# A change to a kernel

A Trainium2 kernel in Tile for eight cores. Each change is traced through the code before it is run; then its result is given, and at the end why.

## The inputs

From the reference program:

~~~python
D_MODEL = 1024
BATCH = 1
SEQ = 512
DEPTH = 2
N_A = DEPTH // 2
N_B = DEPTH - N_A
MIX_W = D_MODEL
MEM_W = D_MODEL
IN_W = MIX_W + MEM_W
POOL_WINDOWS = (2, 4, 8, 16)
N_POOL = len(POOL_WINDOWS)
POOL_C = MIX_W // N_POOL
DIFF_HEADS = 4
DIFF_HD = 128
DIFF_VD = 2 * DIFF_HD
Q_BLOCK = 128
SUBLN_EPS = 1e-5
ROPE_THETA = 500000.0
ROT_DIM = DIFF_HD // 4
N_MEM = 256
MEM_HEADS = 4
MEM_HD = MEM_W // MEM_HEADS
D_FF = ((8 * D_MODEL // 3 + 255) // 256) * 256
NORM_EPS = 1e-6
kernel_name = "yoco_pool_diffattn_memory_block"
_drawn_inputs = setup_float32
def setup_float32(seed: int = 0) -> dict:
    key = jax.random.key(0)
    ks = jax.random.split(key, 24)
    f32 = jnp.float32
    def nrm(k, shape, fan_in):
        return jax.random.normal(k, shape, f32) * (fan_in ** -0.5)
    def gain(k, shape):
        return 1.0 + 0.02 * jax.random.normal(k, shape, f32)
    return {
        "x": jax.random.normal(ks[0], (BATCH, SEQ, D_MODEL), f32),
        "mem": jax.random.normal(ks[1], (BATCH, N_MEM, D_MODEL), f32),
        "w_in": nrm(ks[2], (DEPTH, D_MODEL, IN_W), D_MODEL),
        "w_out": nrm(ks[3], (DEPTH, IN_W, D_MODEL), IN_W),
        "g_mix": gain(ks[4], (DEPTH, D_MODEL)),
        "g_ffn": gain(ks[5], (DEPTH, D_MODEL)),
        "w_gate": nrm(ks[6], (DEPTH, D_MODEL, D_FF), D_MODEL),
        "w_up": nrm(ks[7], (DEPTH, D_MODEL, D_FF), D_MODEL),
        "w_down": nrm(ks[8], (DEPTH, D_FF, D_MODEL), D_FF),
        "g_mem": gain(ks[9], (DEPTH, D_MODEL)),
        "w_mem_kv": nrm(ks[10], (DEPTH, D_MODEL, 2 * MEM_W), D_MODEL),
        "pool_w": nrm(ks[11], (N_A, N_POOL, POOL_C, POOL_C), POOL_C),
        "pool_scale": 1.0 + 0.1 * jax.random.normal(ks[12], (N_A, MIX_W), f32),
        "g_kv": gain(ks[13], (D_MODEL,)),
        "w_kv": nrm(ks[14], (D_MODEL, DIFF_HEADS * 2 * DIFF_HD + DIFF_HEADS * DIFF_VD), D_MODEL),
        "lam_q1": 0.1 * jax.random.normal(ks[15], (N_B, DIFF_HD), f32),
        "lam_k1": 0.1 * jax.random.normal(ks[16], (N_B, DIFF_HD), f32),
        "lam_q2": 0.1 * jax.random.normal(ks[17], (N_B, DIFF_HD), f32),
        "lam_k2": 0.1 * jax.random.normal(ks[18], (N_B, DIFF_HD), f32),
        "g_subln": gain(ks[19], (N_B, DIFF_VD)),
        "g_final": gain(ks[20], (D_MODEL,)),
    }
def setup_float32(seed=0):
    import zlib
    import numpy as np
    out = dict(_drawn_inputs(seed))
    spreads = {}
    factors = {'g_mix': 3.506,
     'g_ffn': 2.816,
     'g_mem': 8.0,
     'g_kv': 4.97,
     'g_subln': 8.0,
     'g_final': 2.945}
    for name, (base, spread) in spreads.items():
        noise = np.random.default_rng([zlib.crc32(name.encode()), seed]).standard_normal(out[name].shape)
        drawn = base * np.exp(spread * noise) if base else spread * noise
        out[name] = __import__('jax').numpy.asarray(drawn.astype(out[name].dtype))
    for name, factor in factors.items():
        out[name] = (out[name] * factor).astype(out[name].dtype)
    return out
def setup_inputs():
    return {k: jnp.asarray(v).astype(jnp.bfloat16) for k, v in setup_float32(0).items()}
~~~

## The kernel

This version passes the check below. Parts that the changes do not touch are left out, as marked.

~~~python
import math
import ml_dtypes
import numpy as np
import concourse.bass as bass
from concourse import mybir
BF = mybir.dt.bfloat16
F32 = mybir.dt.float32
HF = mybir.dt.float16
ACTF = mybir.ActivationFunctionType
OP = mybir.AluOpType
AX = mybir.AxisListType
GROUPS = [list(range(8))]
EIGHT = ("core_a", "core_b", "hbm")
FOUR = ("core_a", "core_b")
NEG = -1.0e30
LAM_INIT = 0.8 - 0.6 * math.exp(-0.3)
FT = ((0, 128), (128, 128), (256, 96))
def input_shard_spec():
    return {
        "w_gate": (None, None, EIGHT),
        "w_up": (None, None, EIGHT),
        "w_down": (None, EIGHT, None),
        "pool_w": (None, FOUR, None, None),
        "pool_scale": (None, FOUR),
    }
def _const_shared():
# ... lines 27 to 32 left out
    for r in range(8):
        for p in range(16):
            c[r * 16 + p, 128 + (r % 2) * 16 + p] = 1.0
            c[r * 16 + p, 160 + p] = 1.0
            for ch in range(4):
                for q in range(2):
                    c[r * 16 + p, 336 + (ch * 2 + q) * 128 + ch * 32 + q * 16 + p] = 1.0
    return c.astype(ml_dtypes.bfloat16)
def _const_quad():
    i = np.arange(128)
    return (((i[:, None] % 32) == (i[None, :] % 32)) / 1024.0).astype(np.float32)
def _const_core():
    out = np.zeros((8, 128, 768), np.float32)
    for pid in range(8):
        g, s = pid // 2, pid % 2
        w = 2 ** (g + 1)
        i = np.arange(128)[:, None]
        t = np.arange(128)[None, :]
        eye = (i == t).astype(np.float32)
        band = ((i <= t) & (i > t - w)).astype(np.float32)
        pd = band / w - eye
        pf = band / np.minimum(t + 1, w) - eye
        po = (i - 128 > t - w).astype(np.float32) / w
        out[pid, :, 0:128] = pf if s == 0 else pd
        out[pid, :, 128:256] = pd
        if s == 1:
            out[pid, 0:16, 256:384] = po[112:128]
        out[pid, 16:32, 384:512] = po[112:128]
        k = np.arange(256)[None, :]
        out[pid, :, 512:768] = np.where(k <= s * 128 + i, 0.0, NEG)
    return out.astype(ml_dtypes.bfloat16)
# ... lines 64 to 77 left out
def kernel(tc, ins, outs):
    nc = tc.nc
    out = outs[0]
    V, A, P, PE, SP = nc.vector, nc.scalar, nc.gpsimd, nc.tensor, nc.sync
# ... lines 82 to 84 left out
    d_shared = nc.inline_tensor(_const_shared(), name="c_shared")
    d_quad = nc.inline_tensor(_const_quad(), name="c_quad")
    d_core = nc.inline_tensor(_const_core(), name="c_core")
    d_rope = nc.inline_tensor(_const_rope(), name="c_rope")
    SYNC = mybir.DependencyInfo(mybir.DependencyClass.Sync, mybir.DependencyReason.DATA)
    ET = mybir.EngineType
    with tc.sbuf_pool(name="wts", bufs=1) as wp, tc.sbuf_pool(name="work", bufs=2) as kp, tc.psum_pool(
        name="ps", bufs=1
    ) as pp, tc.manual_schedule(engines={ET.PE, ET.Activation, ET.DVE, ET.Pool, ET.SP}):
# ... lines 94 to 96 left out
        def W(shape, dt, name):
            return cur["pool"].tile(shape, dt, name=name)
        def S1(shape, dt, name):
            return sp.tile(shape, dt, name=name)
        def mm(shape, name, dt=F32):
            return pp.tile(shape, dt, name=name, tag="mm", bufs=6)
        def hp(shape, name, dt=F32):
            return pp.tile(shape, dt, name=name, tag="hp", bufs=2)
        def gate(dma, after):
            if after is not None:
                tc.add_manual_dep(dma.ins, after.ins.name, SYNC, reason="pace bulk load")
        def kpd(ap):
            return ap.rearrange("(k p) d -> p k d", p=128)
        def bc(ap, n):
            return ap.unsqueeze(2).to_broadcast([ap.shape[0], ap.shape[1], n])
        def cols(t, src, j, after=None):
            gate(SP.dma_start(out=t[:, :, j * 256:(j + 1) * 256], in_=kpd(src[:, bass.ds(grp * 256 + j * 1024, 256)])), after)
        def rows(t, src, j, after=None):
            gate(SP.dma_start(out=t[:, 2 * j:2 * j + 2, :], in_=kpd(src[bass.ds(grp * 256 + j * 1024, 256), :])), after)
        x, mem = ins["x"], ins["mem"]
# ... lines 117 to 119 left out
        cs = W([128, 1360], BF, "cs")
        A.dma_start(out=cs[:, 0:336], in_=d_shared[:, 0:336])
# ... lines 122 to 127 left out
        vecs2 = W([28, 128], BF, "vecs2")
        for r0, nm in ((0, "g_mix"), (16, "g_mem")):
            SP.dma_start(out=vecs[r0:r0 + 16, :], in_=ins[nm][:, :].rearrange("l (k p) -> (l k) p", p=128))
        x_raw = S1([128, 2, 1024], BF, "x_raw")
# ... lines 132 to 134 left out
        w_in0 = S1([128, 8, 512], BF, "w_in0")
        cols(w_mkv0, ins["w_mem_kv"][0], 0)
        xh_raw = S1([32, 1024], BF, "xh_raw")
# ... lines 138 to 146 left out
        cc_t = W([128, 768], BF, "cc_t")
        SP.dma_start(out=cc_t[:], in_=d_core[bass.ds(pid, 1), :, :].rearrange("a p f -> (a p) f"))
        w_pool = S1([128, 2, 256], BF, "w_pool")
        SP.dma_start(out=w_pool[:], in_=kpd(ins["pool_w"][0, 0]))
        w_out0 = S1([128, 4, 1024], BF, "w_out0")
# ... lines 152 to 156 left out
        def ffn_tiles(l):
            return [W([128, 8, 352], BF, f"wg{l}"), W([128, 8, 352], BF, f"wu{l}"), W([128, 3, 1024], BF, f"wd{l}")]
        def load_col(w, i, src, after=None):
            gate(SP.dma_start(out=w[i][:], in_=kpd(src)), after)
        def load_d(w, l, after=None):
            gate(SP.dma_start(out=w[2][:, 0:2, :], in_=kpd(ins["w_down"][l, 0:256, :])), after)
            gate(SP.dma_start(out=w[2][0:96, 2, :], in_=ins["w_down"][l, 256:352, :]), after)
        w_mkv1 = W([128, 8, 512], BF, "w_mkv1")
# ... lines 165 to 168 left out
        ident = cs[:, 0:128]
# ... lines 170 to 176 left out
        quad = W([128, 128], F32, "quad")
        recv0 = [W([128, 1024], HF, f"recv0{h}") for h in range(2)]
# ... lines 179 to 182 left out
        fin_g = [W([128, 8, 256], BF, f"fin_g{h}") for h in range(2)]
        bufs = [t[:] for t in recv0 + recvf + recv1 + xgf + xg1 + fin_g]
        with tc.collective(replica_groups=GROUPS, shared_outs=bufs, sems=16) as cc:
            semq = list(cc.sems)
            def xchg(dst, src, **kw):
                sem = semq.pop(0)
                inc = cc.remote_dma_broadcast_einops(dst, src, remote_sem=sem, **kw)
                cc.wait_inc(sem, inc, acquire=[dst])
            def rstd_of(ss, n, eps, name):
                r = kp.tile([ss.shape[0], 1], F32, name=name)
                A.activation(r[:], ss, ACTF.Ln, bias=epst[eps][0:ss.shape[0], :], scale=1.0 / n)
                A.activation(r[:], r[:], ACTF.Exp, scale=-0.5)
                return r
            def row_ss(raw, rows, name, on_dve):
                sq = kp.tile([rows, 1024], BF, name="sqj" + ("v" if on_dve else "a"), bufs=1)
                ss = kp.tile([rows, 1], F32, name="ss_" + name, bufs=1)
                if on_dve:
                    V.scalar_tensor_tensor(sq[:], raw, 1.0, raw, OP.mult, OP.mult, accum_out=ss[:])
                else:
                    A.activation(sq[:], raw, ACTF.Square, accum_out=ss[:])
                return ss
            def row_scale(raw, r, rows):
                xn = kp.tile([rows, 1024], HF, name="xnj", tag="xnj", bufs=3)
                V.tensor_scalar(xn[:], raw, r[:], None, OP.mult)
                return xn
            def row_tr(xn, rows, name):
                tp = mm([128, 8, rows], name, HF)
                for k in range(8):
                    PE.transpose(tp[:, k, :], xn[:, k * 128:(k + 1) * 128], identh[0:rows, 0:rows])
                return tp
# ... lines 213 to 218 left out
            G_FFN = (gB[:, 0:8], gB[:, 8:16])
            G_KV = gB[:, 16:24]
            def evac(dst, tp, g, lo, hi, n):
                V.tensor_tensor(dst[:, lo:hi, :], tp[:, lo:hi, :], bc(g[:, lo:hi], n), op=OP.mult)
            def evac_act(dst, tp, g, lo, hi):
                for k in range(lo, hi):
                    A.activation(dst[:, k, :], tp[:, k, :], ACTF.Copy, scale=g[:, k:k + 1])
# ... lines 226 to 239 left out
            x0n = row_scale(x_raw[:, 0, :], rx0, 128)
            tx0 = row_tr(x0n, 128, "tx0")
            sx1 = row_ss(x_raw[:, 1, :], 128, "x1", False)
            rx1 = rstd_of(sx1[:], 1024.0, 1e-6, "rx1")
            evac(memT0[:, :, 128:256], tm1, G_MEM0, 0, 5, 128)
            evac_act(memT0[:, :, 128:256], tm1, G_MEM0, 5, 8)
            x1n = row_scale(x_raw[:, 1, :], rx1, 128)
            tx1 = row_tr(x1n, 128, "tx1")
            ssh = row_ss(xh_raw[:], 32, "xh", False)
            rh = rstd_of(ssh[:], 1024.0, 1e-6, "rh")
            evac(xT[:, :, 0:128], tx0, gA[:, 0:8], 0, 8, 128)
            evac(xT[:, :, 128:256], tx1, gA[:, 0:8], 0, 5, 128)
            evac_act(xT[:, :, 128:256], tx1, gA[:, 0:8], 5, 8)
            def mem_kv(mT, w, l):
                km = W([128, 2, 256], HF, f"km{l}")
                vm = W([128, 2, 256], HF, f"vm{l}")
                ps = mm([128, 2, 256], "kvps")
                for dt in range(2):
                    for k in range(8):
                        PE.matmul(ps[:, dt, :], lhsT=w[:, k, dt * 128:(dt + 1) * 128], rhs=mT[:, k, :], start=k == 0, stop=k == 7)
                A.copy(km[:], ps[:])
                yield km, vm
                ps = mm([128, 2, 256], "kvps")
                for mt in range(2):
                    for k in range(8):
                        PE.matmul(ps[:, mt, :], lhsT=mT[:, k, mt * 128:(mt + 1) * 128], rhs=w[:, k, 256:512], start=k == 0, stop=k == 7)
                A.copy(vm[:], ps[:])
                yield km, vm
            g = mem_kv(memT0, w_mkv0, 0)
            km0, vm0 = next(g)
            def softmax(sc, n, name):
                nmx = kp.tile([128, 1], F32, name="nmx_" + name)
                V.tensor_reduce(nmx[:], sc, AX.X, OP.max, negate=True)
                p = kp.tile([128, n], HF, name=f"p_{name}")
                l = kp.tile([128, 1], F32, name="l_" + name)
                A.activation(p[:], sc, ACTF.Exp, bias=nmx[:], accum_out=l[:])
                r = kp.tile([128, 1], F32, name="rl_" + name)
                V.reciprocal(r[:], l[:])
                return p, r
            def mem_attn(qT, km, vm, dst, name):
                sc = mm([128, 256], "msc")
                for dt in range(2):
                    PE.matmul(sc[:], lhsT=qT[:, dt, :], rhs=km[:, dt, :], start=dt == 0, stop=dt == 1)
                p, r = softmax(sc[:], 256, "m" + name)
                V.tensor_scalar(p[:], p[:], r[:], None, OP.mult)
                yield
                tp = mm([128, 2, 128], "mpt", HF)
                for mt in range(2):
                    PE.transpose(tp[:, mt, :], p[:, mt * 128:(mt + 1) * 128], identh[:])
                pT = kp.tile([128, 2, 128], HF, name="mpT")
                V.tensor_copy(pT[:], tp[:])
                yield
                o = mm([128, 2, 128], "mo")
                for dt in range(2):
                    for mt in range(2):
                        PE.matmul(o[:, dt, :], lhsT=vm[:, mt, dt * 128:(dt + 1) * 128], rhs=pT[:, mt, :], start=mt == 0, stop=mt == 1)
                A.copy(dst, o[:])
                yield
            def out_proj(mixT, w, dst):
                send = kp.tile([128, 1024], HF, name="send1")
                ps = [mm([128, 512], "ops") for _ in range(2)]
                def part(kts, first):
                    for n in range(2):
                        for i, kt in enumerate(kts):
                            mk["ops"] = PE.matmul(ps[n][:], lhsT=mixT[:, kt, :], rhs=w[:, kt, n * 512:(n + 1) * 512], start=first and i == 0, stop=not first and i == 1, skip_group_check=True)
                part((2, 3), True)
                yield
                part((0, 1), False)
                V.tensor_copy(send[:, 0:512], ps[0][:])
                A.copy(send[:, 512:1024], ps[1][:])
                xchg(dst[:], send[:], rearrange="R (S p) f -> S (R p) f")
                yield
            mk = {}
            mix0 = S1([128, 4, 256], HF, "mix0")
            u = S1([128, 2, 256], HF, "u")
            uh = S1([32, 256], HF, "uh")
            def q_tile(t):
                ps = mm([128, 2, 128], "qps")
                for dt in range(2):
                    for k in range(8):
                        PE.matmul(ps[:, dt, :], lhsT=w_in0[:, k, 256 + dt * 128:384 + dt * 128], rhs=xT[:, k, t * 128:(t + 1) * 128], start=k == 0, stop=k == 7)
                q = S1([128, 2, 128], HF, f"q0{t}")
                A.activation(q[:], ps[:], ACTF.Copy, scale=0.0625)
                return q
            def u_tile(t):
                ps = mm([128, 256], "ups")
                for k in range(8):
                    PE.matmul(ps[:], lhsT=xT[:, k, t * 128:(t + 1) * 128], rhs=w_in0[:, k, 0:256], start=k == 0, stop=k == 7)
                A.copy(u[:, t, :], ps[:])
            def pool_tile(t):
                pl = kp.tile([128, 2, 128], HF, name="pl")
                ps = mm([128, 2, 128], "plps")
                for ct in range(2):
                    c0 = ct * 128
                    PE.matmul(ps[:, ct, :], lhsT=u[:, t, c0:c0 + 128], rhs=cc_t[:, t * 128:(t + 1) * 128], start=True, stop=False)
                    PE.matmul(ps[:, ct, :], lhsT=uh[:, c0:c0 + 128], rhs=cc_t[0:32, 256 + t * 128:384 + t * 128], start=False, stop=True)
                V.tensor_copy(pl[:], ps[:])
                return pl
            def pool_out(t, pl):
                ps = mm([128, 2, 128], "yps")
                for et in range(2):
                    for ct in range(2):
                        PE.matmul(ps[:, et, :], lhsT=w_pool[:, ct, et * 128:(et + 1) * 128], rhs=pl[:, ct, :], start=ct == 0, stop=ct == 1)
                sl = slice(t * 128, (t + 1) * 128)
                A.activation(mix0[:, 0, sl], ps[:, 0, :], ACTF.Copy, scale=gB[:, 24:25])
                V.tensor_scalar(mix0[:, 1, sl], ps[:, 1, :], gB[:, 25:26], None, OP.mult)
            def mattn0(t, q):
                return mem_attn(q[:], km0, vm0, mix0[:, 2:4, t * 128:(t + 1) * 128], f"0{t}")
            q00 = q_tile(0)
            xhn = row_scale(xh_raw[:], rh, 32)
            txh = row_tr(xhn, 32, "txh")
            evac(memT1[:, :, 0:128], tm0, G_MEM1, 0, 8, 128)
            evac(xT[:, :, 256:288], txh, gA[:, 0:8], 0, 8, 32)
            next(g)
            evac(memT1[:, :, 128:256], tm1, G_MEM1, 0, 8, 128)
            ma0 = mattn0(0, q00)
            next(ma0)
            uhps = mm([32, 256], "uhps")
            for k in range(8):
                PE.matmul(uhps[:], lhsT=xT[:, k, 256:288], rhs=w_in0[:, k, 0:256], start=k == 0, stop=k == 7)
            A.copy(uh[:], uhps[:])
            vt2 = hp([128, 28], "vt2", BF)
            PE.transpose(vt2[:], vecs2[:], ident[0:28, 0:28])
            V.tensor_copy(gB[:], vt2[:])
            u_tile(0)
            next(ma0)
            q01 = q_tile(1)
            pl0 = pool_tile(0)
            next(ma0)
            pool_out(0, pl0)
            po0 = out_proj(mix0[:, :, 0:128], w_out0, recv0[0])
            next(po0)
            next(po0)
            ma1 = mattn0(1, q01)
            next(ma1)
            u_tile(1)
            g = mem_kv(memT1, w_mkv1, 1)
            next(g)
            next(ma1)
            pl1 = pool_tile(1)
            next(ma1)
            pool_out(1, pl1)
            po1 = out_proj(mix0[:, :, 128:256], w_out0, recv0[1])
            next(po1)
            def norm_part(hsrc, g, dst, keep=None):
                sq = kp.tile([128, 8, 32], BF, name="nsq")
                A.activation(sq[:], hsrc, ACTF.Square)
                hg = hsrc
                if g is not None:
                    hgt = kp.tile([128, 8, 32], F32, name="hg")
                    V.tensor_tensor(hgt[:], hsrc, bc(g, 32), op=OP.mult)
                    hg = hgt[:]
                if keep is not None:
                    V.tensor_copy(keep[:], hsrc)
                yield
                ss = hp([128, 32], "ss")
                for k in range(8):
                    PE.matmul(ss[:], lhsT=ones, rhs=sq[:, k, :], start=k == 0, stop=k == 7)
                r = kp.tile([128, 32], F32, name="nr")
                A.activation(r[:], ss[:], ACTF.Ln, bias=epst[1e-6][:])
                A.activation(r[:], r[:], ACTF.Exp, scale=-0.5)
                xn = kp.tile([128, 16, 8, 2], HF, name="nxn")
                V.tensor_tensor(
                    xn[:].rearrange("p t k q -> p k q t"),
                    hg.rearrange("p k (q t) -> p k q t", q=2),
                    r[:].rearrange("p (q t) -> p q t", q=2).unsqueeze(1).to_broadcast([128, 8, 2, 16]),
                    op=OP.mult,
                )
                xchg(dst[:], xn[:].rearrange("p t k q -> p (t k q)"), repeat="R p c -> S p R c")
                yield
            def toks(xg):
                return xg[:].rearrange("p r c -> p (r c)").rearrange("p (t k q) -> p k q t", k=8, q=2)
            h1 = [W([128, 8, 32], F32, f"h1{h}") for h in range(2)]
            def first_sum(h):
                ps = hp([128, 8, 32], "fs0")
                for k in range(8):
                    PE.matmul(ps[:, k, :], lhsT=xo[:, h, k * 128:(k + 1) * 128], rhs=ident[0:32, 0:32], start=k == 0, stop=False, skip_group_check=True)
                yield
                for k in range(8):
                    mk["fs", h] = PE.matmul(ps[:, k, :], lhsT=recv0[h][:, k * 128:(k + 1) * 128], rhs=sel4, start=False, stop=k == 7, skip_group_check=True)
                yield from norm_part(ps[:], G_FFN[0], xgf[h], keep=h1[h])
            def mix_sum(h, hold, hn):
                ps = hp([128, 8, 32], "msum")
                for k in range(8):
                    PE.matmul(ps[:, k, :], lhsT=recv1[h][:, k * 128:(k + 1) * 128], rhs=sel4, start=True, stop=True)
                V.tensor_tensor(hn[:], ps[:], hold[:], op=OP.add)
                yield from norm_part(hn[:], G_FFN[1], xgf[h])
            def ffn_sum(h, hold, hn):
                ps = hp([128, 8, 32], "fsum")
                for q in range(2):
                    for k in range(8):
                        PE.matmul(ps[:, k, q * 16:(q + 1) * 16], lhsT=recvf[h][:, q, k * 128:(k + 1) * 128], rhs=sel8, start=True, stop=True)
                V.tensor_tensor(hn[:], ps[:], hold[:], op=OP.add)
                yield from norm_part(hn[:], None, xg1[h])
            def ffn(h, w, split=False):
                wg, wu, wd = w
                act = kp.tile([128, 3, 256], BF, name="act")
                xv = toks(xgf[h])
                for i, (f0, fs) in enumerate(FT):
                    gu = mm([128, 2, 256], "gu")
                    for j, wj in enumerate((wg, wu)):
                        for k in range(8):
                            last = PE.matmul(gu[0:fs, j, :], lhsT=wj[:, k, f0:f0 + fs], rhs=xv[:, k], start=k == 0, stop=k == 7)
                    th = kp.tile([128, 256], F32, name="th")
                    A.activation(th[0:fs, :], gu[0:fs, 0, :], ACTF.Exp, scale=-1.0)
                    A.activation(th[0:fs, :], th[0:fs, :], ACTF.Ln, bias=1.0)
                    A.activation(th[0:fs, :], th[0:fs, :], ACTF.Exp, scale=-1.0)
                    tg = kp.tile([128, 256], F32, name="tg")
                    V.tensor_tensor(tg[0:fs, :], th[0:fs, :], gu[0:fs, 0, :], op=OP.mult)
                    V.tensor_tensor(act[0:fs, i, :], tg[0:fs, :], gu[0:fs, 1, :], op=OP.mult)
                    yield last
                send = kp.tile([128, 2, 1024], HF, name="sendf")
                dps = {}
                for q in range(2):
                    for n in range(2):
                        dps[q, n] = mm([128, 512], "dps")
                for i, (f0, fs) in enumerate(FT):
                    for q in range(2):
                        for n in range(2):
                            last = PE.matmul(dps[q, n][:], lhsT=act[0:fs, i, q * 128:(q + 1) * 128], rhs=wd[0:fs, i, n * 512:(n + 1) * 512], start=i == 0, stop=i == 2, skip_group_check=True)
                    if i == 1 and split:
                        yield last
                for q in range(2):
                    for n in range(2):
                        (V.tensor_copy if n == 0 else A.copy)(send[:, q, n * 512:(n + 1) * 512], dps[q, n][:])
                xchg(recvf[h][:], send[:], rearrange="R (S p) q f -> S (R p) q f")
                yield last
            f0, f1 = first_sum(0), first_sum(1)
            next(f0)
            next(f0)
            cols(w_mkv1, ins["w_mem_kv"][1], 1, mk["fs", 0])
            SP.dma_start(out=cs[:, 336:1360], in_=d_shared[:, 336:1360])
            SP.dma_start(out=quad[:], in_=d_quad[:, :])
            next(po1)
            next(f0)
            next(f1)
# ... lines 476 to 495 left out
            m0 = next(fa)
            load_d(ffn0, 0, m0)
            cols(w_kv, ins["w_kv"], 0, m0)
            cols(w_kv, ins["w_kv"], 1, m0)
            SP.dma_start(out=rope[:], in_=d_rope[bass.ds(pid, 1), :, :, :].rearrange("a p i t -> (a p) i t"))
            for j, nm in enumerate(("lam_q1", "lam_k1", "lam_q2", "lam_k2")):
                SP.dma_start(out=lamv[:, j, :], in_=ins[nm][0:1, :].to_broadcast([128, 128]))
            for c in range(4):
                SP.dma_start(out=gfin[c * 32:(c + 1) * 32, :], in_=ins["g_final"][c * 256:(c + 1) * 256].unsqueeze(0).to_broadcast([32, 256]))
            next(fa)
            next(fa)
            next(fb)
# ... lines 508 to 514 left out
            for k in range(4):
                V.tensor_scalar(w_kvh[:, k, :], w_kv[:, k, :], G_KV[:, k:k + 1], None, OP.mult)
            next(sa)
            next(fb)
            for k in range(4, 8):
                V.tensor_scalar(w_kvh[:, k, :], w_kv[:, k, :], G_KV[:, k:k + 1], None, OP.mult)
            next(sa)
            next(fb)
            m3 = next(fb)
            rows(w_out1, ins["w_out"][1], 1, m3)
            rows(w_out1, ins["w_out"][1], 0, m3)
            for k in range(8):
                V.tensor_scalar(w_inh[:, k, :], w_in1[:, k, :], G_MIX1[:, k:k + 1], None, OP.mult)
            prod = kp.tile([128, 2, 128], F32, name="prod", tag="hg")
# ... lines 529 to 538 left out
            def rope_apply(dst, n, col, name):
                rps = mm([32, 2, n], "rps")
                for c in range(2):
                    PE.matmul(rps[:, c, :], lhsT=perm, rhs=dst[:, c, :], start=True, stop=True)
                cosb = rope[:, 0, col:col + n].unsqueeze(1).to_broadcast([32, 2, n])
                sinb = rope[:, 1, col:col + n].unsqueeze(1).to_broadcast([32, 2, n])
                t1 = kp.tile([32, 2, n], HF, name="rt1" + name)
                t2 = kp.tile([32, 2, n], HF, name="rt2" + name)
                V.tensor_tensor(t1[:], dst[0:32], cosb, op=OP.mult)
                V.tensor_tensor(t2[:], rps[:], sinb, op=OP.mult)
                V.tensor_tensor(dst[0:32], t1[:], t2[:], op=OP.add)
            def mixer1(h):
# ... lines 551 to 554 left out
                mixT = kp.tile([128, 4, 128], HF, name="mixT")
                qd = kp.tile([128, 2, 128], HF, name="qd")
                qm = kp.tile([128, 2, 128], HF, name="qm")
                kps = mm([128, 2, 256], "kps")
                for c in range(2):
                    for k in range(8):
                        PE.matmul(kps[:, c, :], lhsT=w_kvh[:, k, c * 128:(c + 1) * 128], rhs=xv[:, k], start=k == 0, stop=k == 7)
                A.copy(kT[:, :, b:n], kps[:])
                yield "K"
                qps_ = mm([128, 4, 128], "qps1")
                def qmm(ms):
                    for m in ms:
                        for k in range(8):
                            mk["q", h] = PE.matmul(qps_[:, m, :], lhsT=w_inh[:, k, m * 128:(m + 1) * 128], rhs=xv[:, k, bass.ds(par, 1), :], start=k == 0, stop=k == 7)
# ... lines 569 to 577 left out
                def vmm(q):
                    for k in range(8):
                        PE.matmul(vps[:, q, :], lhsT=xv[:, k, q, :], rhs=w_kvh[:, k, 256:512], start=k == 0, stop=k == 7)
# ... lines 581 to 593 left out
                for c in range(2):
                    t = kp.tile([128, 1], F32, name=f"nmxd{c}")
                    V.tensor_reduce(t[:], scs[c], AX.X, OP.max, negate=True)
                    nm.append(t)
                for c in range(2):
                    pc = kp.tile([128, n], HF, name=f"pd{c}{h}", bufs=1)
                    lc = kp.tile([128, 1], F32, name=f"ld{c}")
# ... lines 601 to 603 left out
                r = [kp.tile([128, 1], F32, name=f"rd{c}") for c in range(2)]
                V.reciprocal(r[0][:], l[0][:])
                V.reciprocal(r[1][:], l[1][:])
                cf = kp.tile([128, 1], F32, name="cf")
# ... lines 608 to 615 left out
                aT = kp.tile([128, 4, 128], HF, name="aT")
# ... lines 617 to 622 left out
                osq = kp.tile([128, 256], BF, name="osq")
                oss = kp.tile([128, 1], F32, name="oss")
                A.activation(osq[:], o[:], ACTF.Square, scale=r[0][:], accum_out=oss[:])
                rs = rstd_of(oss[:], 256.0, 1e-5, "ors")
                on = kp.tile([128, 256], HF, name="on")
# ... lines 628 to 639 left out
                yield "ops"
            def run(gen, upto):
                while next(gen) != upto:
                    pass
            a, b = mixer1(0), mixer1(1)
            run(a, "K")
            next(sb)
            run(a, "Qm")
            next(sb)
            run(a, "sc")
            load_col(ffn1, 0, ins["w_gate"][1], mk["q", 0])
            load_col(ffn1, 1, ins["w_up"][1], mk["q", 0])
            load_d(ffn1, 1, mk["q", 0])
            run(b, "K")
            run(a, "dpt")
            run(b, "Qm")
            run(a, "pre")
            run(b, "Qd")
            run(a, "ops")
            run(b, "V1")
            run(b, "sc")
            sa = mix_sum(0, h2[0], h3[0])
            run(b, "mpt")
            next(sa)
            run(b, "dpt")
            next(sa)
            run(b, "pre")
            fa, fb = ffn(0, ffn1, split=True), ffn(1, ffn1, split=True)
            next(fa)
            run(b, "ops")
            next(fa)
            next(fa)
            sb = mix_sum(1, h2[1], h3[1])
            next(sb)
            next(fa)
            next(sb)
            next(fa)
            next(fb)
            next(fb)
            next(fb)
            next(fb)
            def final(h):
                hz = kp.tile([128, 8, 128], BF, name="hz")
                V.memset(hz[:], 0.0)
                for c in range(4):
                    V.tensor_copy(hz[:, 2 * c:2 * c + 2, c * 32:(c + 1) * 32], h3[h][:, 2 * c:2 * c + 2, :])
                fs = hp([128, 256], "fin")
                for k in range(8):
                    PE.matmul(fs[:, (k % 2) * 128:(k % 2) * 128 + 128], lhsT=hz[:, k, :], rhs=ident, start=k == 0, stop=False, skip_group_check=True)
                yield
                for q in range(2):
                    for c in range(4):
                        PE.matmul(fs[:], lhsT=selp[c * 2 + q], rhs=recvf[h][:, q, c * 256:(c + 1) * 256], start=False, stop=q == 1 and c == 3, skip_group_check=True)
                junk = kp.tile([128, 256], BF, name="osq")
                ss = kp.tile([128, 1], F32, name="fss")
                A.activation(junk[:], fs[:], ACTF.Square, accum_out=ss[:])
                sp_ = mm([128, 1], "fsp")
                PE.matmul(sp_[:], lhsT=quad[:], rhs=ss[:], start=True, stop=True)
                r = rstd_of(sp_[:], 1.0, 1e-6, "fr")
                fo = kp.tile([128, 256], BF, name="fo")
                V.scalar_tensor_tensor(fo[:], fs[:], r[:], gfin[:], OP.mult, OP.mult)
                xchg(fin_g[h][:], fo[:], repeat="R p c -> S p R c")
                ov = out[0, h * 256:(h + 1) * 256, :].rearrange("(q r p) (c f) -> c q p r f", q=2, p=16, c=4)
                for c in range(4):
                    for q in range(2):
                        i = c * 32 + q * 16
                        (SP if q == 0 else A).dma_start(out=ov[c, q], in_=fin_g[h][i:i + 16, :, :])
                yield
            e0, e1 = final(0), final(1)
            next(e0)
            next(e1)
            next(fb)
# ... lines 712 to 715 left out
~~~

## The check

Each version is built for the chip and then run in the instruction-level simulator with its race detector on. The run must end, and the outputs must be finite and agree with the reference within bounds. A version can fail by a data race, a semaphore race, a deadlock, NaN or inf, wrong values, a read of memory that it has not written, or a refusal by the build. The simulator fills memory that was never written with NaN and refuses most reads of bytes that still belong to an earlier tile. Tile gives a tile its slot at its first write; tiles of one tag take their slots in the order in which the code first writes them, while other ready work may be reordered; a deadlock over slots is found when the kernel is built.

## Change 1, to the kernel above

~~~diff
--- before.py
+++ after.py
@@ -36,11 +36,11 @@
             c[r * 16 + p, 160 + p] = 1.0
             for ch in range(4):
                 for q in range(2):
-                    c[r * 16 + p, 336 + (ch * 2 + q) * 128 + ch * 32 + q * 16 + p] = 1.0
+                    c[r * 16 + p, 336 + (ch * 2 + q) * 128 + (q * 16 + p) * 4 + ch] = 1.0
     return c.astype(ml_dtypes.bfloat16)
 def _const_quad():
     i = np.arange(128)
-    return (((i[:, None] % 32) == (i[None, :] % 32)) / 1024.0).astype(np.float32)
+    return (((i[:, None] // 4) == (i[None, :] // 4)) / 1024.0).astype(np.float32)
 def _const_core():
     out = np.zeros((8, 128, 768), np.float32)
     for pid in range(8):
@@ -239,17 +239,11 @@
             rx0 = rstd_of(sx0[:], 1024.0, 1e-6, "rx0")
             x0n = row_scale(x_raw[:, 0, :], rx0, 128)
             tx0 = row_tr(x0n, 128, "tx0")
-            sx1 = row_ss(x_raw[:, 1, :], 128, "x1", False)
-            rx1 = rstd_of(sx1[:], 1024.0, 1e-6, "rx1")
             evac(memT0[:, :, 128:256], tm1, G_MEM0, 0, 5, 128)
             evac_act(memT0[:, :, 128:256], tm1, G_MEM0, 5, 8)
-            x1n = row_scale(x_raw[:, 1, :], rx1, 128)
-            tx1 = row_tr(x1n, 128, "tx1")
+            evac(xT[:, :, 0:128], tx0, gA[:, 0:8], 0, 8, 128)
             ssh = row_ss(xh_raw[:], 32, "xh", False)
             rh = rstd_of(ssh[:], 1024.0, 1e-6, "rh")
-            evac(xT[:, :, 0:128], tx0, gA[:, 0:8], 0, 8, 128)
-            evac(xT[:, :, 128:256], tx1, gA[:, 0:8], 0, 5, 128)
-            evac_act(xT[:, :, 128:256], tx1, gA[:, 0:8], 5, 8)
             def mem_kv(mT, w, l):
                 km = W([128, 2, 256], HF, f"km{l}")
                 vm = W([128, 2, 256], HF, f"vm{l}")
@@ -295,92 +289,7 @@
                         PE.matmul(o[:, dt, :], lhsT=vm[:, mt, dt * 128:(dt + 1) * 128], rhs=pT[:, mt, :], start=mt == 0, stop=mt == 1)
                 A.copy(dst, o[:])
                 yield
-            def out_proj(mixT, w, dst):
-                send = kp.tile([128, 1024], HF, name="send1")
-                ps = [mm([128, 512], "ops") for _ in range(2)]
-                def part(kts, first):
-                    for n in range(2):
-                        for i, kt in enumerate(kts):
-                            mk["ops"] = PE.matmul(ps[n][:], lhsT=mixT[:, kt, :], rhs=w[:, kt, n * 512:(n + 1) * 512], start=first and i == 0, stop=not first and i == 1, skip_group_check=True)
-                part((2, 3), True)
-                yield
-                part((0, 1), False)
-                V.tensor_copy(send[:, 0:512], ps[0][:])
-                A.copy(send[:, 512:1024], ps[1][:])
-                xchg(dst[:], send[:], rearrange="R (S p) f -> S (R p) f")
-                yield
             mk = {}
-            mix0 = S1([128, 4, 256], HF, "mix0")
-            u = S1([128, 2, 256], HF, "u")
-            uh = S1([32, 256], HF, "uh")
-            def q_tile(t):
-                ps = mm([128, 2, 128], "qps")
-                for dt in range(2):
-                    for k in range(8):
-                        PE.matmul(ps[:, dt, :], lhsT=w_in0[:, k, 256 + dt * 128:384 + dt * 128], rhs=xT[:, k, t * 128:(t + 1) * 128], start=k == 0, stop=k == 7)
-                q = S1([128, 2, 128], HF, f"q0{t}")
-                A.activation(q[:], ps[:], ACTF.Copy, scale=0.0625)
-                return q
-            def u_tile(t):
-                ps = mm([128, 256], "ups")
-                for k in range(8):
-                    PE.matmul(ps[:], lhsT=xT[:, k, t * 128:(t + 1) * 128], rhs=w_in0[:, k, 0:256], start=k == 0, stop=k == 7)
-                A.copy(u[:, t, :], ps[:])
-            def pool_tile(t):
-                pl = kp.tile([128, 2, 128], HF, name="pl")
-                ps = mm([128, 2, 128], "plps")
-                for ct in range(2):
-                    c0 = ct * 128
-                    PE.matmul(ps[:, ct, :], lhsT=u[:, t, c0:c0 + 128], rhs=cc_t[:, t * 128:(t + 1) * 128], start=True, stop=False)
-                    PE.matmul(ps[:, ct, :], lhsT=uh[:, c0:c0 + 128], rhs=cc_t[0:32, 256 + t * 128:384 + t * 128], start=False, stop=True)
-                V.tensor_copy(pl[:], ps[:])
-                return pl
-            def pool_out(t, pl):
-                ps = mm([128, 2, 128], "yps")
-                for et in range(2):
-                    for ct in range(2):
-                        PE.matmul(ps[:, et, :], lhsT=w_pool[:, ct, et * 128:(et + 1) * 128], rhs=pl[:, ct, :], start=ct == 0, stop=ct == 1)
-                sl = slice(t * 128, (t + 1) * 128)
-                A.activation(mix0[:, 0, sl], ps[:, 0, :], ACTF.Copy, scale=gB[:, 24:25])
-                V.tensor_scalar(mix0[:, 1, sl], ps[:, 1, :], gB[:, 25:26], None, OP.mult)
-            def mattn0(t, q):
-                return mem_attn(q[:], km0, vm0, mix0[:, 2:4, t * 128:(t + 1) * 128], f"0{t}")
-            q00 = q_tile(0)
-            xhn = row_scale(xh_raw[:], rh, 32)
-            txh = row_tr(xhn, 32, "txh")
-            evac(memT1[:, :, 0:128], tm0, G_MEM1, 0, 8, 128)
-            evac(xT[:, :, 256:288], txh, gA[:, 0:8], 0, 8, 32)
-            next(g)
-            evac(memT1[:, :, 128:256], tm1, G_MEM1, 0, 8, 128)
-            ma0 = mattn0(0, q00)
-            next(ma0)
-            uhps = mm([32, 256], "uhps")
-            for k in range(8):
-                PE.matmul(uhps[:], lhsT=xT[:, k, 256:288], rhs=w_in0[:, k, 0:256], start=k == 0, stop=k == 7)
-            A.copy(uh[:], uhps[:])
-            vt2 = hp([128, 28], "vt2", BF)
-            PE.transpose(vt2[:], vecs2[:], ident[0:28, 0:28])
-            V.tensor_copy(gB[:], vt2[:])
-            u_tile(0)
-            next(ma0)
-            q01 = q_tile(1)
-            pl0 = pool_tile(0)
-            next(ma0)
-            pool_out(0, pl0)
-            po0 = out_proj(mix0[:, :, 0:128], w_out0, recv0[0])
-            next(po0)
-            next(po0)
-            ma1 = mattn0(1, q01)
-            next(ma1)
-            u_tile(1)
-            g = mem_kv(memT1, w_mkv1, 1)
-            next(g)
-            next(ma1)
-            pl1 = pool_tile(1)
-            next(ma1)
-            pool_out(1, pl1)
-            po1 = out_proj(mix0[:, :, 128:256], w_out0, recv0[1])
-            next(po1)
             def norm_part(hsrc, g, dst, keep=None):
                 sq = kp.tile([128, 8, 32], BF, name="nsq")
                 A.activation(sq[:], hsrc, ACTF.Square)
@@ -457,21 +366,109 @@
                     for q in range(2):
                         for n in range(2):
                             last = PE.matmul(dps[q, n][:], lhsT=act[0:fs, i, q * 128:(q + 1) * 128], rhs=wd[0:fs, i, n * 512:(n + 1) * 512], start=i == 0, stop=i == 2, skip_group_check=True)
-                    if i == 1 and split:
+                    if i < 2 and split:
                         yield last
                 for q in range(2):
                     for n in range(2):
                         (V.tensor_copy if n == 0 else A.copy)(send[:, q, n * 512:(n + 1) * 512], dps[q, n][:])
                 xchg(recvf[h][:], send[:], rearrange="R (S p) q f -> S (R p) q f")
                 yield last
+            def out_proj(mixT, w, dst):
+                send = kp.tile([128, 1024], HF, name="send1")
+                ps = [mm([128, 512], "ops") for _ in range(2)]
+                def part(kts, first):
+                    for n in range(2):
+                        for i, kt in enumerate(kts):
+                            mk["ops"] = PE.matmul(ps[n][:], lhsT=mixT[:, kt, :], rhs=w[:, kt, n * 512:(n + 1) * 512], start=first and i == 0, stop=not first and i == 1, skip_group_check=True)
+                part((2, 3), True)
+                yield
+                part((0, 1), False)
+                V.tensor_copy(send[:, 0:512], ps[0][:])
+                A.copy(send[:, 512:1024], ps[1][:])
+                xchg(dst[:], send[:], rearrange="R (S p) f -> S (R p) f")
+                yield
+            mix0 = S1([128, 4, 256], HF, "mix0")
+            u = S1([128, 2, 256], HF, "u")
+            uh = S1([32, 256], HF, "uh")
+            def q_tile(t):
+                ps = mm([128, 2, 128], "qps")
+                for dt in range(2):
+                    for k in range(8):
+                        PE.matmul(ps[:, dt, :], lhsT=w_in0[:, k, 256 + dt * 128:384 + dt * 128], rhs=xT[:, k, t * 128:(t + 1) * 128], start=k == 0, stop=k == 7)
+                q = S1([128, 2, 128], HF, f"q0{t}")
+                A.activation(q[:], ps[:], ACTF.Copy, scale=0.0625)
+                return q
+            def u_tile(t):
+                ps = mm([128, 256], "ups")
+                for k in range(8):
+                    PE.matmul(ps[:], lhsT=xT[:, k, t * 128:(t + 1) * 128], rhs=w_in0[:, k, 0:256], start=k == 0, stop=k == 7)
+                A.copy(u[:, t, :], ps[:])
+            def pool_tile(t):
+                pl = kp.tile([128, 2, 128], HF, name="pl")
+                ps = mm([128, 2, 128], "plps")
+                for ct in range(2):
+                    c0 = ct * 128
+                    PE.matmul(ps[:, ct, :], lhsT=u[:, t, c0:c0 + 128], rhs=cc_t[:, t * 128:(t + 1) * 128], start=True, stop=False)
+                    PE.matmul(ps[:, ct, :], lhsT=uh[:, c0:c0 + 128], rhs=cc_t[0:32, 256 + t * 128:384 + t * 128], start=False, stop=True)
+                V.tensor_copy(pl[:], ps[:])
+                return pl
+            def pool_out(t, pl):
+                ps = mm([128, 2, 128], "yps")
+                for et in range(2):
+                    for ct in range(2):
+                        PE.matmul(ps[:, et, :], lhsT=w_pool[:, ct, et * 128:(et + 1) * 128], rhs=pl[:, ct, :], start=ct == 0, stop=ct == 1)
+                sl = slice(t * 128, (t + 1) * 128)
+                A.activation(mix0[:, 0, sl], ps[:, 0, :], ACTF.Copy, scale=gB[:, 24:25])
+                V.tensor_scalar(mix0[:, 1, sl], ps[:, 1, :], gB[:, 25:26], None, OP.mult)
+            def mattn0(t, q):
+                return mem_attn(q[:], km0, vm0, mix0[:, 2:4, t * 128:(t + 1) * 128], f"0{t}")
+            q00 = q_tile(0)
+            evac(memT1[:, :, 0:128], tm0, G_MEM1, 0, 8, 128)
+            xhn = row_scale(xh_raw[:], rh, 32)
+            sx1 = row_ss(x_raw[:, 1, :], 128, "x1", False)
+            rx1 = rstd_of(sx1[:], 1024.0, 1e-6, "rx1")
+            txh = row_tr(xhn, 32, "txh")
+            evac(xT[:, :, 256:288], txh, gA[:, 0:8], 0, 8, 32)
+            evac(memT1[:, :, 128:256], tm1, G_MEM1, 0, 8, 128)
+            x1n = row_scale(x_raw[:, 1, :], rx1, 128)
+            u_tile(0)
+            ma0 = mattn0(0, q00)
+            next(ma0)
+            uhps = mm([32, 256], "uhps")
+            for k in range(8):
+                PE.matmul(uhps[:], lhsT=xT[:, k, 256:288], rhs=w_in0[:, k, 0:256], start=k == 0, stop=k == 7)
+            A.copy(uh[:], uhps[:])
+            vt2 = hp([128, 28], "vt2", BF)
+            PE.transpose(vt2[:], vecs2[:], ident[0:28, 0:28])
+            V.tensor_copy(gB[:], vt2[:])
+            next(g)
+            next(ma0)
+            pl0 = pool_tile(0)
+            next(ma0)
+            tx1 = row_tr(x1n, 128, "tx1")
+            pool_out(0, pl0)
+            po0 = out_proj(mix0[:, :, 0:128], w_out0, recv0[0])
+            next(po0)
+            next(po0)
+            evac(xT[:, :, 128:256], tx1, gA[:, 0:8], 0, 5, 128)
+            evac_act(xT[:, :, 128:256], tx1, gA[:, 0:8], 5, 8)
+            q01 = q_tile(1)
+            u_tile(1)
             f0, f1 = first_sum(0), first_sum(1)
             next(f0)
+            ma1 = mattn0(1, q01)
+            next(ma1)
+            g = mem_kv(memT1, w_mkv1, 1)
+            next(g)
             next(f0)
-            cols(w_mkv1, ins["w_mem_kv"][1], 1, mk["fs", 0])
-            SP.dma_start(out=cs[:, 336:1360], in_=d_shared[:, 336:1360])
-            SP.dma_start(out=quad[:], in_=d_quad[:, :])
+            next(ma1)
+            pl1 = pool_tile(1)
+            next(ma1)
+            next(f0)
+            pool_out(1, pl1)
+            po1 = out_proj(mix0[:, :, 128:256], w_out0, recv0[1])
             next(po1)
-            next(f0)
+            next(po1)
             next(f1)
             next(f1)
             next(f1)
@@ -495,13 +492,16 @@
             fa, fb = ffn(0, ffn0), ffn(1, ffn0, split=True)
             m0 = next(fa)
             load_d(ffn0, 0, m0)
+            cols(w_mkv1, ins["w_mem_kv"][1], 1, m0)
             cols(w_kv, ins["w_kv"], 0, m0)
             cols(w_kv, ins["w_kv"], 1, m0)
+            SP.dma_start(out=cs[:, 336:1360], in_=d_shared[:, 336:1360])
+            SP.dma_start(out=quad[:], in_=d_quad[:, :])
             SP.dma_start(out=rope[:], in_=d_rope[bass.ds(pid, 1), :, :, :].rearrange("a p i t -> (a p) i t"))
             for j, nm in enumerate(("lam_q1", "lam_k1", "lam_q2", "lam_k2")):
                 SP.dma_start(out=lamv[:, j, :], in_=ins[nm][0:1, :].to_broadcast([128, 128]))
             for c in range(4):
-                SP.dma_start(out=gfin[c * 32:(c + 1) * 32, :], in_=ins["g_final"][c * 256:(c + 1) * 256].unsqueeze(0).to_broadcast([32, 256]))
+                SP.dma_start(out=gfin[c::4, :], in_=ins["g_final"][c * 256:(c + 1) * 256].unsqueeze(0).to_broadcast([32, 256]))
             next(fa)
             next(fa)
             next(fb)
@@ -514,15 +514,14 @@
             sa = ffn_sum(0, h1[0], h2[0])
             for k in range(4):
                 V.tensor_scalar(w_kvh[:, k, :], w_kv[:, k, :], G_KV[:, k:k + 1], None, OP.mult)
+            next(fb)
             next(sa)
             next(fb)
+            next(sa)
             for k in range(4, 8):
                 V.tensor_scalar(w_kvh[:, k, :], w_kv[:, k, :], G_KV[:, k:k + 1], None, OP.mult)
-            next(sa)
             next(fb)
-            m3 = next(fb)
-            rows(w_out1, ins["w_out"][1], 1, m3)
-            rows(w_out1, ins["w_out"][1], 0, m3)
+            next(fb)
             for k in range(8):
                 V.tensor_scalar(w_inh[:, k, :], w_in1[:, k, :], G_MIX1[:, k:k + 1], None, OP.mult)
             prod = kp.tile([128, 2, 128], F32, name="prod", tag="hg")
@@ -558,7 +557,7 @@
                 kps = mm([128, 2, 256], "kps")
                 for c in range(2):
                     for k in range(8):
-                        PE.matmul(kps[:, c, :], lhsT=w_kvh[:, k, c * 128:(c + 1) * 128], rhs=xv[:, k], start=k == 0, stop=k == 7)
+                        mk["k", h] = PE.matmul(kps[:, c, :], lhsT=w_kvh[:, k, c * 128:(c + 1) * 128], rhs=xv[:, k], start=k == 0, stop=k == 7)
                 A.copy(kT[:, :, b:n], kps[:])
                 yield "K"
                 qps_ = mm([128, 4, 128], "qps1")
@@ -641,48 +640,11 @@
             def run(gen, upto):
                 while next(gen) != upto:
                     pass
-            a, b = mixer1(0), mixer1(1)
-            run(a, "K")
-            next(sb)
-            run(a, "Qm")
-            next(sb)
-            run(a, "sc")
-            load_col(ffn1, 0, ins["w_gate"][1], mk["q", 0])
-            load_col(ffn1, 1, ins["w_up"][1], mk["q", 0])
-            load_d(ffn1, 1, mk["q", 0])
-            run(b, "K")
-            run(a, "dpt")
-            run(b, "Qm")
-            run(a, "pre")
-            run(b, "Qd")
-            run(a, "ops")
-            run(b, "V1")
-            run(b, "sc")
-            sa = mix_sum(0, h2[0], h3[0])
-            run(b, "mpt")
-            next(sa)
-            run(b, "dpt")
-            next(sa)
-            run(b, "pre")
-            fa, fb = ffn(0, ffn1, split=True), ffn(1, ffn1, split=True)
-            next(fa)
-            run(b, "ops")
-            next(fa)
-            next(fa)
-            sb = mix_sum(1, h2[1], h3[1])
-            next(sb)
-            next(fa)
-            next(sb)
-            next(fa)
-            next(fb)
-            next(fb)
-            next(fb)
-            next(fb)
             def final(h):
                 hz = kp.tile([128, 8, 128], BF, name="hz")
                 V.memset(hz[:], 0.0)
                 for c in range(4):
-                    V.tensor_copy(hz[:, 2 * c:2 * c + 2, c * 32:(c + 1) * 32], h3[h][:, 2 * c:2 * c + 2, :])
+                    V.tensor_copy(hz[:, 2 * c:2 * c + 2, c::4], h3[h][:, 2 * c:2 * c + 2, :])
                 fs = hp([128, 256], "fin")
                 for k in range(8):
                     PE.matmul(fs[:, (k % 2) * 128:(k % 2) * 128 + 128], lhsT=hz[:, k, :], rhs=ident, start=k == 0, stop=False, skip_group_check=True)
@@ -699,16 +661,49 @@
                 fo = kp.tile([128, 256], BF, name="fo")
                 V.scalar_tensor_tensor(fo[:], fs[:], r[:], gfin[:], OP.mult, OP.mult)
                 xchg(fin_g[h][:], fo[:], repeat="R p c -> S p R c")
-                ov = out[0, h * 256:(h + 1) * 256, :].rearrange("(q r p) (c f) -> c q p r f", q=2, p=16, c=4)
-                for c in range(4):
-                    for q in range(2):
-                        i = c * 32 + q * 16
-                        (SP if q == 0 else A).dma_start(out=ov[c, q], in_=fin_g[h][i:i + 16, :, :])
-                yield
+                ov = out[0, h * 256:(h + 1) * 256, :].rearrange("(q r p) (c f) -> q (p c) r f", q=2, p=16, c=4)
+                for q in range(2):
+                    (SP if q == 0 or h == 0 else A).dma_start(out=ov[q], in_=fin_g[h][q * 64:(q + 1) * 64, :, :])
+                yield
+            a, b = mixer1(0), mixer1(1)
+            run(a, "K")
+            next(sb)
+            run(a, "Qm")
+            next(sb)
+            run(a, "sc")
+            run(b, "K")
+            rows(w_out1, ins["w_out"][1], 1, mk["k", 1])
+            rows(w_out1, ins["w_out"][1], 0, mk["k", 1])
+            load_col(ffn1, 0, ins["w_gate"][1], mk["k", 1])
+            load_col(ffn1, 1, ins["w_up"][1], mk["k", 1])
+            load_d(ffn1, 1, mk["k", 1])
+            run(a, "dops")
+            run(b, "Qm")
+            run(a, "dot")
+            run(b, "Qd")
+            run(a, "ops")
+            run(b, "sc")
+            sa = mix_sum(0, h2[0], h3[0])
+            run(b, "mpt")
+            next(sa)
+            run(b, "dpt")
+            next(sa)
+            run(b, "ops")
+            fa, fb = ffn(0, ffn1, split=True), ffn(1, ffn1, split=True)
+            next(fa)
+            next(fa)
+            sb = mix_sum(1, h2[1], h3[1])
+            next(sb)
+            next(fa)
+            next(sb)
+            next(fa)
+            next(fa)
+            next(fa)
             e0, e1 = final(0), final(1)
             next(e0)
             next(e1)
-            next(fb)
+            for _ in range(6):
+                next(fb)
             next(e0)
             next(e1)
             late_cm.__exit__(None, None, None)
~~~

### Trace

1. Diff, in order.
   - `_const_shared`: selector column becomes `(q*16+p)*4+ch`. `_const_quad`: groups become `//4`.
   - Halo/x prologue: `sx1`, `rx1`, `x1n`, `tx1` move later; the `tx0` evacuation moves up (tags `xnj`, `sqja`, `mm`).
   - `out_proj` to `mattn0` definitions and layer-0 issue order move below `ffn`; `first_sum(0)` is woven into them (tags `mm`, `hp`).
   - `ffn`: `i < 2 and split` adds a yield.
   - `cols(w_mkv1, …, 1)`, `cs[:, 336:1360]` and `quad` loads move behind `m0`; `gfin[c::4, :]`.
   - Layer-0 `fb`/`sa` order changes; `w_out1` rows leave that place; `mk["k", h]` is new.
   - Layer-1 drive: new stop labels, loads gated on `mk["k", 1]`, `final` moved up with `c::4`, merged stores, six `next(fb)`.

2. Does the new final layout agree with itself? `hz[:, 2*c:2*c+2, c::4]` has 32 columns for every c (0,4,…,124; last 3,7,…,127), matching 32 tokens of `h3`. The matmul puts column j on output partition j, so token t and chunk c land on 4t+c. The selector for q=1, p=15, ch=3 is 31*4+3=127; for q=0, p=0, ch=0 it is 0. Rows r*16+p still sum eight cores. Both parts of the sum agree.

3. `quad` with `//4` sums partitions 4t..4t+3, the four chunks of one token, divided by 1024. `gfin[c::4]` puts chunk c on partitions 4t+c, 32 of them. All four writes together cover 128 partitions before `V.scalar_tensor_tensor`. A partition step of 4 is in dim 0 of a DMA operand, not of a compute operand; the Trainium skill's DMA page faults later dims that step partitions, not this one.

4. Stores: `"(q r p) (c f) -> q (p c) r f"`. p steps 1024, c steps 256 with count 4, and 4*256=1024, so (p c) is one stride of 256 with 64 entries. Destination `ov[q]` is [64, 8, 256]; source `fin_g[h][q*64:(q+1)*64]` is [64, 8, 256], partition q*64+4p+c. Same elements, each named once. The four transfers write disjoint rows (h and q differ), so SP and A need no mutual order.

5. `hz` write is a VectorE bf16 SBUF write with step 4 after its memset: legal. In `fs`, k=0 carries `start`, which clears the bank's bits; k=1 covers the other half and overwrites; later matmuls accumulate. That flag order is unchanged by the permutation.

6. Prologue: does `x1n` find a slot in `xnj` (3)? After `x0n` come `xhn` then `x1n`; earlier ones are read by transposes issued earlier. `tx1`, the reader of `x1n`, is issued later, but no further `xnj` tile exists to block. `sqja` has one slot, with `xh` then `x1` on ScalarE in order.

7. Who writes what the layer-0 reads take? `xT[:, :, 0:128]` is evacuated before `q_tile(0)` and `u_tile(0)`; `xT[:, :, 256:288]` before `uhps`; `xT[:, :, 128:256]` before `q_tile(1)` and `u_tile(1)`. `vm0` is written by `next(g)` before the third `next(ma0)` reads it. `gB` is copied from `vt2` before `pool_out(0, pl0)` and before `G_FFN[0]` in `norm_part`. `km0` precedes `next(ma0)`. All closed.

8. Slots of `mm` (6). `tm0` and `tm1` are freed by the `memT1` evacuations, `tx0` by its early evacuation. Then ups, msc, uhps, kvps, mpt, plps, mo are each drained in the code before the next phase. At `po0`: `tx1`, `yps` and two `ops`, four live. Afterwards `tx1` is evacuated, then `qps` and `ups` follow. No tile waits on a later release.

9. Slots of `hp` (2). `fs0` of half 0 stays open over the other work, then `ss` takes the second slot. `Square`, `hg` and `keep` read `fs0` before `ss` is issued, so `fs0` of half 1 gets a slot. `vt2` is drained before. `f0` is advanced 3 times, `f1` 3, `po1` 2: exact yields.

10. Does PE wait on something only sent later? The second `next(f0)` reads `recv0[0]`, sent by `po0` on every core earlier in the same order. `xgf[0]` goes out before `po1`; nothing for `po1` depends on another core's later step. No cycle.

11. `fb` of layer 0: 3 + 2 + 1 = 6 yields now, formerly 5. Printed advances were 4 and are now 5. The passing version needed 5 to send `recvf[1]`, so one lies in the omitted lines, giving 6. Between the dps yields only `fsum` and `ss` of `hp` intervene, while four `dps` hold `mm`. Closed.

12. Layer 1: `fa` gets 2+1+3=6; `sa` 2, `sb` 2; `fb` 6 by the loop. `fin` takes both `hp` slots at `next(e0)`, `next(e1)`; `fb` uses only `mm`, so holding them blocks nothing. `fsp` uses `mm` after `dps` drained. `h3[1]` is written in the first `next(sb)`, before `final(1)` reads it.

13. Late loads: `w_out1` and `ffn1` wait on `mk["k", 1]`, set by `run(b, "K")` just before. That matmul needs `xg1[1]`, sent by the two `next(sb)` earlier, which need neither weight. `cs[:, 336:1360]` and `quad` are read only in `final`; `ident` and the other early views were loaded by `cs[:, 0:336]`.

14. Remote overwrites: `recvf[1]` of layer 1 is written by peers only after receiving this core's `xgf[1]` from `mix_sum(1)`, which needs `h2[1]`, made after reading the old `recvf[1]`. `xgf[0]` in layer 1 needs this core's `recv1` share, which follows its old `ffn(0)`. The order is by data. Exchanges remain 16 for `sems=16`, one semaphore each.

15. Is `w_mkv1` columns 256:512 written before `vm1` reads them? The load now follows `m0`. The second advance of the layer-1 `g` lies in omitted lines; if it came before `fa` is advanced, this would be an unwritten read. This stays open. Labels "dops" and "dot" and mixer1's PSUM peak are in omitted lines too; `run` passes any intermediate yield, and a label not yielded would stop the build.

16. No printed line gives a fault: layout, generator counts, slots and cross-core order agree. The riskiest new access is the moved `w_mkv1` half, whose reader is unprinted; among printed ones it is the store of `fin_g`, closed by `q (p c) r f` matching `(q*16+p)*4+ch`. The forecast is a pass, with doubt left for the omitted reader and labels.

Verdict before the run: it passes the check (chance of passing: 76 in 100).

### Result

The version passed the check.

## Why change 1 passed

A near version read memory that it had not written, or went out of bounds:

~~~text
concourse.bass_interp.WorkerFailure: Worker process crashed during simulation: 1 (exit code 1), 2 (exit code 1), 3 (exit code 1), 4 (exit code 1), 5 (exit code 1), 6 (exit code 1), 7 (exit code 1), 8 (exit code 1)
Worker 1 raised ValueError: gfin_614: access pattern [[1024, 32], [1, 1024]] at element offset 0, with 2-byte elements, spans bytes [0, 2048) of each partition, counted from the tensor's first byte there, but the tensor's bytes there are [0, 512). On trn2 a run past the end does not wrap into the next partition: it lands on whatever is allocated after the tensor in the same one. Keep the access inside the tensor, or allocate one tensor that covers the whole range
[cut]
~~~

From that version to this one:

~~~diff
--- before.py
+++ after.py
@@ -501,5 +501,6 @@
             for j, nm in enumerate(("lam_q1", "lam_k1", "lam_q2", "lam_k2")):
                 SP.dma_start(out=lamv[:, j, :], in_=ins[nm][0:1, :].to_broadcast([128, 128]))
-            SP.dma_start(out=gfin[:].rearrange("(t c) f -> t c f", c=4), in_=ins["g_final"][:].rearrange("(c f) -> c f", c=4).unsqueeze(0).to_broadcast([32, 4, 256]))
+            for c in range(4):
+                SP.dma_start(out=gfin[c::4, :], in_=ins["g_final"][c * 256:(c + 1) * 256].unsqueeze(0).to_broadcast([32, 256]))
             next(fa)
             next(fa)
~~~

The easiest place to break is the new `gfin` layout. In `final`, `c::4` in `hz` and the column `(q * 16 + p) * 4 + ch` put token t, chunk c on partition 4t+c, so chunk c of `g_final` must reach partitions c, c+4, …, c+124.

The passing line does this with four DMAs, `out=gfin[c::4, :]`. The partition step of 4 sits in dim 0 and each row writes 256 two-byte elements, 512 bytes, which is the whole row. Four times 32 rows cover all 128 partitions.

The near version tried one DMA, `gfin[:].rearrange("(t c) f -> t c f", c=4)`. Its later dim c steps whole partitions. The message shows the merged pattern `[[1024, 32], [1, 1024]]`: 32 partitions of 1024 elements, bytes `[0, 2048)`, where the tensor has `[0, 512)`.

The deciding rule is in the Trainium skill's DMA rules: partitions come from dim 0 alone, and later steps run on inside the same partition. The message agrees that a run past the end does not wrap into the next partition. The DRAM side is exempt, so `q (p c) r f` in the store is sound, with `fin_g` sliced by plain partitions. The group `// 4` in `_const_quad` matches the same layout. Behaviour of either version on a chip: not run.

The trace in hindsight. The forecast was right. Step 3 decided it: it saw that `gfin[c::4]` keeps the partition step in dim 0 and that the skill faults later dims that step partitions, which is exactly where the near version failed. One detail of step 11 is off: the first `next(sa)`, which issues `fsum`, comes before the `next(fb)` that first writes the four `dps`, so `fsum` does not fall between the `dps` yields; the slots close all the same. Recounted: six yields for the split `ffn`, six advances of `fa`, and 16 exchanges all hold. Step 16 named the `w_mkv1` half as riskiest, and the `fin_g` store among the printed accesses, though the near run points to `gfin`. Step 15's doubts, the `w_mkv1` half and the labels "dops" and "dot", are settled by the pass. Steps 11, 13, 14 and 15 leaned partly on left-out lines: an unseen advance of `fb`, the views of `cs`, the `recv1` exchanges, and the second advance of `g`.

To carry over. When a change interleaves rows over partitions, check that each SBUF-side DMA pattern keeps its partition step in dim 0, as `gfin[c::4, :]` does, and that its later dims stay inside one row.
